# A change to a kernel

A Trainium2 kernel in raw Bass. Each change is traced through the code before it is run; then its result is given, and at the end why.

## The inputs

From the reference program:

~~~python
D_MODEL = 1024
BATCH = 1
SEQ = 512
DEPTH = 2
GRID_W = 64
CTX_LEN = 256
HEAD_DIM = 64
N_GROUPS = 4
GROUP_WIDTH = D_MODEL // N_GROUPS
MIX_WIDTH = N_GROUPS * GROUP_WIDTH
N_HEADS = GROUP_WIDTH // HEAD_DIM
N_KV_HEADS = N_HEADS // 2
KV_WIDTH = N_KV_HEADS * HEAD_DIM
WIN = 128
BLOCK = 128
NA_ROWS = 8
NA_COLS = 16
HGRN_CHUNK = 64
D_FF = 256 * ((8 * D_MODEL // 3 + 255) // 256)
CONV_W = 3
ROPE_BASE = 10000.0
ALPHA = (2 * DEPTH) ** 0.25
BETA = (8 * DEPTH) ** -0.25
EPS = 1e-6
IN_SPLIT = (GROUP_WIDTH, KV_WIDTH, KV_WIDTH,
            GROUP_WIDTH, KV_WIDTH, KV_WIDTH,
            GROUP_WIDTH, GROUP_WIDTH, GROUP_WIDTH, GROUP_WIDTH, GROUP_WIDTH,
            GROUP_WIDTH, GROUP_WIDTH, GROUP_WIDTH)
IN_WIDTH = sum(IN_SPLIT)
kernel_name = 'hybrid_parallel_groups_dit_block'
_drawn_inputs = setup_inputs
def setup_inputs(seed: int = 0) -> dict:
    key = jax.random.key(seed)
    ks = jax.random.split(key, 19)
    f32 = jnp.float32
    nrm = lambda k, shape, s: jax.random.normal(k, shape, f32) * s
    return {
        'x': nrm(ks[0], (BATCH, SEQ, D_MODEL), 1.0),
        'c': nrm(ks[1], (BATCH, D_MODEL), 1.0),
        'ctx': nrm(ks[2], (BATCH, CTX_LEN, D_MODEL), 1.0),
        'c_ctx': nrm(ks[3], (D_MODEL,), 1.0),
        'w_mod': nrm(ks[4], (DEPTH, D_MODEL, 6 * D_MODEL), 0.5 * D_MODEL ** -0.5),
        'b_mod': nrm(ks[5], (DEPTH, 6 * D_MODEL), 0.02),
        'w_in': nrm(ks[6], (DEPTH, D_MODEL, IN_WIDTH), D_MODEL ** -0.5),
        'w_out': nrm(ks[7], (DEPTH, MIX_WIDTH, D_MODEL), BETA * MIX_WIDTH ** -0.5),
        'ln_g': 1.0 + nrm(ks[8], (DEPTH, 2, D_MODEL), 0.02),
        'ln_b': nrm(ks[9], (DEPTH, 2, D_MODEL), 0.02),
        'attn_sink': nrm(ks[10], (DEPTH, N_HEADS), 1.0),
        'qk_norm': 1.0 + nrm(ks[11], (DEPTH, 2, HEAD_DIM), 0.02),
        'hgrn_lb_logits': nrm(ks[12], (2, DEPTH, GROUP_WIDTH), 1.0),
        'hgrn_onorm': 1.0 + nrm(ks[13], (DEPTH, GROUP_WIDTH), 0.02),
        'na_rpb': nrm(ks[14], (DEPTH, N_HEADS, 2 * NA_ROWS - 1, 2 * NA_COLS - 1), 0.1),
        'ffn_w_up': nrm(ks[15], (DEPTH, D_MODEL, 2 * D_FF), D_MODEL ** -0.5),
        'ffn_conv_w': nrm(ks[16], (DEPTH, CONV_W, 2 * D_FF), CONV_W ** -0.5),
        'ffn_conv_b': nrm(ks[17], (DEPTH, 2 * D_FF), 0.02),
        'ffn_w_down': nrm(ks[18], (DEPTH, D_FF, D_MODEL), BETA * D_FF ** -0.5),
    }
def setup_inputs(seed=0):
    import zlib
    import numpy as np
    out = dict(_drawn_inputs(seed))
    spreads = {}
    factors = {'ctx': 6.257,
     'c_ctx': 2.754,
     'b_mod': 5.721,
     'attn_sink': 64.0,
     'qk_norm': 8.0,
     'hgrn_lb_logits': 8.0,
     'hgrn_onorm': 47.695,
     'na_rpb': 64.0,
     'ffn_conv_b': 8.0}
    for name, (base, spread) in spreads.items():
        noise = np.random.default_rng([zlib.crc32(name.encode()), seed]).standard_normal(out[name].shape)
        drawn = base * np.exp(spread * noise) if base else spread * noise
        out[name] = jnp.asarray(drawn.astype(out[name].dtype))
    for name, factor in factors.items():
        out[name] = (out[name] * factor).astype(out[name].dtype)
    return out
~~~

## The kernel

This version passes the check below. Parts that the changes do not touch are left out, as marked.

~~~python
import concourse.bass as bass
from concourse import mybir
from contextlib import ExitStack
import math
D_MODEL, SEQ, CTX, DEPTH = 1024, 512, 256, 2
P = 128
KT = D_MODEL // P
TOK = SEQ + CTX
NLT, NCT = SEQ // P, CTX // P
NT = NLT + NCT
HEADS, HD = 4, 64
D_FF = 256 * ((8 * D_MODEL // 3 + 255) // 256)
FT = D_FF // P
# ... lines 14 to 17 left out
LEVELS = 7
# ... lines 19 to 34 left out
EARLY = 5
# ... lines 36 to 66 left out
    jobs, at = [], 0.0
# ... lines 68 to 74 left out
def weight_splits(l):
# ... lines 76 to 78 left out
    for key, _, at in jobs:
# ... lines 80 to 84 left out
    for at in own_slots:
        opening = max(jobs_at[at][0], jobs_at[at - 1][-1]) if at else -1
        behind[opening] = at + 1
    for at in range(own_slots[-1] + 2, len(order)):
        b, need = begin[at - 1], begin[at]
        for q in range(PIECES):
            i = b + 2 if order[at] == QD else b + 1 + (q // 2 if need >= b + 3 else 0)
# ... lines 92 to 98 stand in the diff
    for l in range(DEPTH):
        own, beside = mixer_jobs(l)
# ... lines 101 to 128 left out
        kind, l = key[:2]
# ... lines 130 to 141 left out
def hybrid_backbone(nc, weights, x, ctx_in, consts, masks, params, bias_d, ln_rows, kept, out):
# ... lines 143 to 150 left out
    def sem(name):
        return stack.enter_context(nc.semaphore(name))
    with stack:
        H = sb("H", NT * D_MODEL)
        X = sb("X", KT * TOK)
        U = sb("U", 21504)
        W = sb("W", 9984)
        WR = sb("WR", RING * SLOT)
        CN = sb("CN", 1024)
        MK = sb("MK", 2 * LEVELS * 64, u8)
        PR = sb("PR", 1312)
        MOD = sb("MOD", DEPTH * 96)
        SC = sb("SC", 104)
        ST = sb("ST", 4 * 32 + 64 + 64)
# ... lines 165 to 175 left out
        h3 = H[:, :].rearrange("p (t d) -> p t d", t=NT)
# ... lines 177 to 186 left out
        cq, ci = uview(0, 2, TOK), uview(1536, NT, 256)
# ... lines 188 to 202 left out
        lbl = PR[:, 464:472].rearrange("p (l e) -> p l e", l=DEPTH)
        qkn = PR[:, 472:728].rearrange("p (l w d) -> p l w d", l=DEPTH, w=2)
        onorm = PR[:, 728:1240].rearrange("p (l c) -> p l c", l=DEPTH)
        sinkv = PR[:, 1240:1248].rearrange("p (l h) -> p l h", l=DEPTH)
        scv = SC[:, 0:16].rearrange("p (k v) -> p k v", k=KT)
        lb4 = SC[:, 16:24].rearrange("p (l e) -> p l e", l=DEPTH)
        oml4 = SC[:, 24:32].rearrange("p (l e) -> p l e", l=DEPTH)
        lbt = SC[:, 32:48].rearrange("p (a e) -> p a e", a=4)
        cexp = SC[:, 48:64]
# ... lines 212 to 247 left out
        EX = [W[:, i * 1152:(i + 1) * 1152].rearrange("p (e t) -> p e t", e=9) for i in range(2)]
        QE = [W[:, 2304 + i * 1024:2304 + (i + 1) * 1024] for i in range(2)]
        QL = [q[:, P:].rearrange("p (m t) -> p m t", m=LEVELS) for q in QE]
        KE = [W[:, 4352 + i * 1024:4352 + (i + 1) * 1024].rearrange("p (e t) -> p e t", e=8) for i in range(2)]
        YB = [W[:, 6400 + i * 256:6400 + (i + 1) * 256] for i in range(2)]
        QK = [W[:, 6912 + i * 128:6912 + (i + 1) * 128] for i in range(4)]
        KB = [W[:, 7424 + i * 128:7424 + (i + 1) * 128] for i in range(4)]
        CB = [W[:, 7936 + i * 128:7936 + (i + 1) * 128] for i in range(2)]
        AT = [[W[:, 8192 + (2 * d + i) * 256:8192 + (2 * d + i + 1) * 256].rearrange("p (h t) -> p h t", h=2)
# ... lines 257 to 261 left out
        PT = [W[:, 3072 + i * 1536:3072 + (i + 1) * 1536] for i in range(2)]
        RB = [W[:, 6144 + i * 256:6144 + (i + 1) * 256] for i in range(2)]
        stat = ST[:, 0:128].rearrange("p (q s h) -> p q s h", q=4, s=8)
        lnp_of = lambda m: W[:, 1536:3584] if m % 2 else U[:, FT * TOK - 2048:FT * TOK]
# ... lines 266 to 271 left out
        bnb = ST[:, 0:96].rearrange("p (r c) -> p r c", r=6)
        ross = ST[:, 192:192 + 24]
        DEC = ST[:, 216:220]
        nsink = ST[:, 236:244].rearrange("p (l h) -> p l h", l=DEPTH)
        at = [W[:, 1536 + i * 768:1536 + (i + 1) * 768] for i in range(2)]
        vt = [W[:, 3072 + i * 768:3072 + (i + 1) * 768] for i in range(2)]
        sl = [W[:, 4608 + i * 768:4608 + (i + 1) * 768] for i in range(2)]
        w_arrived = [sem(f"w_arrived{r}") for r in range(RING + 1 + ENTRANCE)]
        consts_in = sem("consts_in")
        masks_in = sem("masks_in")
        h_in = sem("h_in")
        sc_ready = sem("sc_ready")
        e_lb = sem("e_lb")
# ... lines 285 to 287 left out
        out_stored = sem("out_stored")
        dve_step = sem("dve_step")
# ... lines 290 to 333 left out
        lnr = sem("lnr")
# ... lines 335 to 341 stand in the diff
        kd_in = sem("kd_in")
        fine = sem("fine")
        atd = sem("atd")
        o_sum = sem("o_sum")
# ... lines 346 to 368 left out
        acc_sum = sem("acc_sum")
# ... lines 370 to 378 stand in the diff
        conv_done = sem("conv_done")
        gate_ready = sem("gate_ready")
        hid_ready = sem("hid_ready")
        zeroed = sem("zeroed")
# ... lines 383 to 437 left out
        units = []
# ... lines 439 to 454 left out
        beside, pieces_at = {}, {}
# ... lines 456 to 556 left out
        tiles_before = [sum(tiles(l) for l, _ in res[:m]) for m in range(5)]
# ... lines 558 to 597 left out
        splits = [weight_splits(l) for l in range(DEPTH)]
# ... lines 599 to 626 left out
        def unit_end(l):
            us = [u for u in units if u.l <= l]
# ... lines 629 to 642 left out
        def restored_by(m):
            return sum(restored[:m])
        def turned(u, hh):
            return bank(2 + 2 * (u.g % 2) + hh)[:, LEVELS * 64:LEVELS * 64 + 64]
        def later(a, u, w):
            return a.rearrange("p (n f t) -> p n f t", f=2, t=w)[:, :, 1 - u.d, :]
        block = stack.enter_context(nc.Block())
        @block.sync
        def _(sp):
            for dst, src in ((PR[:, 0:1312], params), (CN[:, :], consts)):
                sp.dma_start(dst, src).then_inc(consts_in, 16)
            sp.dma_start(h3[:, 0:NLT, :], x.rearrange("(t p) d -> p t d", p=P)).then_inc(h_in, 16)
            for n, key in enumerate(STREAM):
                place, count, before = PLAN[n]
                if before is not None:
                    sp.wait_ge(*release[STREAM[before]])
                if n == MOD_FIRST + 2:
                    sp.dma_start(W[:, 0:2 * LEVELS * 64], masks).then_inc(masks_in, 16)
                    sp.dma_start(h3[:, NLT:NT, :], ctx_in.rearrange("(t p) d -> p t d", p=P)).then_inc(h_in, 16)
                if place == 0 and key[0] == "in" and key[1] > 0 and STREAM[before][1] < key[1]:
                    sp.wait_ge(acc_sum, 2 * tiles_before[2 * key[1]])
# ... lines 664 to 671 stand in the diff
                place, count, _ = PLAN[SLOT_AT[key]]
# ... lines 673 to 687 left out
            def mod_sums(mac, out4):
                pe.wait_ge(mac_done, mac - (24 + EARLY - MOD_FIRST))
# ... lines 690 to 809 left out
            def project(l, j, piece):
                if piece == 0:
                    if j.freed:
                        pe.wait_ge(job_act, j.freed)
                    pe.wait_ge(in_low, pieces_to(l, j.order, PIECES - 1))
                    con = j.b if j.kind == "feat" else 2 * j.a >= NLT
                    if con:
                        pe.wait_ge(x_ctx, KT * (l + 1))
                    pe.wait_ge(xl_pool, POOL_K * (2 * l + 1 + con))
                    pe.wait_ge(xl_dve, (KT - POOL_K) * (2 * l + 1 + con))
                if j.kind == "tok":
                    i, ks = piece // 2, range(4 * (piece % 2), 4 * (piece % 2) + 4)
                else:
                    i, ks = 0, range(2 * piece, 2 * piece + 2)
                for k in ks:
                    for n, (wl, xl) in enumerate(((False, False), (True, False), (False, True))):
                        mm = job_product(j, i, k, wl, xl, start=(k == 0 and n == 0), stop=(k == KT - 1 and n == 2))
                if piece < PIECES - 1:
                    return
                mm.then_inc(job_sum, 1)
                for n in j.mods:
                    mod_columns(n)
                for q in j.turns:
                    pe.wait_ge(roped, q.r + 1)
                    if q.r >= 1:
                        pe.wait_ge(qk_in, q.r)
                    tb = bank(7)
                    r3 = rot[q.r % 2].rearrange("p (i c) -> p i c", i=2)
                    if q.slot in (QA, QB):
                        for g in range(2):
                            for i in range(2):
                                mm = pe.transpose(tb[:, g * 256 + i * P:g * 256 + (i + 1) * P],
                                                  r3[:, i, g * P:(g + 1) * P], ident)
                    else:
                        for i in range(2):
                            mm = pe.transpose(tb[:, i * P:(i + 1) * P], r3[:, i, 0:P], ident)
                    mm.then_inc(rot_tp, 1)
            def hgrn(l):
                us = units_of[l]
# ... lines 849 to 852 left out
                def score_maps(u):
                    par = u.g % 2
                    pe.wait_ge(qe, u.no + 1)
                    pe.wait_ge(zeroed, l + 2)
# ... lines 857 to 862 left out
                    mm.then_inc(maps, 1)
# ... lines 864 to 868 left out
                def outputs(u):
# ... lines 870 to 872 left out
                    if u.no >= 1:
# ... lines 874 to 880 stand in the diff
                            pe.wait_ge(s_new, prev.ns + 1)
                        pe.matmul(ob[:, P:P + 2], QK[u.g % 4], sel, start=True, stop=True)
# ... lines 883 to 888 left out
                        mm.then_inc(o_sum, 1)
# ... lines 890 to 892 left out
                for i in range(len(us) + 1):
                    if i < len(us):
                        u = us[i]
                        pe.wait_ge(ke, u.g + 1)
                        if i >= 2:
                            if us[i - 2].out:
                                pe.wait_ge(atd, us[i - 2].no + 1)
                            if us[i - 2].state:
                                pe.wait_ge(kd_in, us[i - 2].ns + 1)
                        if u.out:
# ... lines 903 to 911 stand in the diff
                pe.wait_ge(job_act, jobs_of[l][-1].after[0])
# ... lines 913 to 1081 left out
            def ffn_up(l):
                us = ups_of[l]
# ... lines 1084 to 1099 left out
            for l in range(DEPTH):
                if l > 0:
                    pe.wait_ge(acc_read, 2 * tiles_before[2 * l])
# ... lines 1103 to 1107 left out
                pe.wait_ge(acc_read, 2 * tiles_before[2 * l + 1])
# ... lines 1109 to 1111 left out
            pe.wait_ge(acc_read, 2 * tiles_before[2 * DEPTH])
        @block.scalar
        def _(act):
            steps = [0]
            def step(ins):
                steps[0] += 1
                ins.then_inc(act_step, 1)
                act.wait_ge(act_step, steps[0])
            act.wait_ge(consts_in, 32)
            act.activation(SC[:, 0:16], cvec, ACT.Silu).then_inc(sc_ready, 1)
            act.wait_ge(dve_step, 2)
            act.activation(cexp[:, 8:16], cexp[:, 0:8], ACT.Exp).then_inc(e_lb, 1)
            def copy_mod(n):
                act.wait_ge(mod_prod, n + 1)
                if n >= 4:
                    act.wait_ge(mod_sum, n - 3)
                act.activation(modrow[:, n % 4, :], mod_bank(n)[:, 0:256], ACT.Copy).then_inc(mod_copied, 1)
# ... lines 1129 to 1131 left out
            def high_weights(l, at, q):
                place, count, _ = PLAN[SLOT_AT["in", l, ORDERS[l][at], 0]]
                if q == 0:
                    act.wait_ge(w_arrived[place], 16 * count)
                    if at >= 2:
                        act.wait_ge(job_sum, last_sum[l, at - 2])
                    elif l > 0 and at == 1:
                        act.wait_ge(acc_sum, 2 * tiles_before[2 * l])
                    if ORDERS[l][at] == QD:
                        act.wait_ge(roped, rope_end(l) - 1)
                    if ORDERS[l][at] == KD:
                        act.wait_ge(roped, rope_end(l))
                        act.wait_ge(rot_tp, rope_end(l))
                act.activation(high_piece(l, at, q), raw_piece(WR, l, at, q), ACT.Copy).then_inc(in_high, 1)
# ... lines 1146 to 1189 left out
            def take_projections(l, js):
                dest = {QC: lambda a: cq[:, a, :], FCF: lambda a: cz[0][:, a, :], FCB: lambda a: cz[1][:, a, :],
                        QD: lambda a: qT["D"][:, a, :], KD: lambda a: kT["D"][:, a, :]}
                tok_dest = {IC: ci, GC: cg, VD: vv["D"]}
                for n_j, j in enumerate(js):
                    if j.kind == "mod":
                        copy_mod(MOD_FIRST + j.mac - 1)
                    else:
                        act.wait_ge(job_sum, j.sum)
                        ps3 = bank(j.bank).rearrange("p (i c) -> p i c", i=2)
                        if j.kind == "feat":
                            lo, hi = (0, SEQ) if j.b == 0 else (SEQ, TOK)
                            func, sc = {QC: (ACT.Silu, 1.0), FCF: (ACT.Exp, -1.0), FCB: (ACT.Exp, -1.0)}.get(
                                j.slot, (ACT.Copy, 1.0))
                            ins = act.activation(dest[j.slot](j.a)[:, lo:hi], bank(j.bank)[:, 0:hi - lo], func, scale=sc)
                        elif j.rope:
                            if j.slot in (KVA, KVB):
                                v = vv["A" if j.slot == KVA else "B"]
                                act.activation(v[:, 2 * j.a:2 * j.a + 2, :], ps3[:, :, P:], ACT.Copy)
                            if j.r >= 3:
                                act.wait_ge(roped, j.r - 2)
                            ins = act.activation(raw_of(j), bank(j.bank), ACT.Copy)
                        else:
                            ins = act.activation(tok_dest[j.slot][:, 2 * j.a:2 * j.a + 2, :], ps3,
                                                 ACT.Silu if j.slot == GC else ACT.Copy)
                        ins.then_inc(job_act, 1)
                    if js is own_of[l]:
                        if l == 0 and j.kind != "mod" and j.sum == 3:
                            for k in range(KT):
                                high_context(l, k)
                        if n_j in splits[l][0]:
                            for q in range(PIECES):
                                high_weights(l, splits[l][0][n_j], q)
                    for q in j.turns:
                        act.wait_ge(rot_tp, q.r + 1)
                        grp = "A" if q.slot in (QA, KVA) else "B"
                        tb = bank(7)
                        cols = slice(q.a * 256, q.a * 256 + 256)
                        if q.slot in (QA, QB):
                            ins = act.activation(qT[grp][:, :, cols], tb.rearrange("p (g t) -> p g t", g=2), ACT.Copy)
                        else:
                            ins = act.activation(kT[grp][:, 0, cols], tb[:, 0:256], ACT.Copy)
                        ins.then_inc(qk_in, 1)
            def hgrn(l):
                us = units_of[l]
                act.preload_act_table_set("natural_log_exp_and_others")
                for i in range(-3, len(us)):
                    if 0 <= i + 3 < len(us):
# ... lines 1238 to 1244 stand in the diff
                        act.wait_ge(subs, u.g + 1)
                        if u.g >= 2:
# ... lines 1247 to 1252 stand in the diff
                        if u.out:
                            for m in range(ACT_LEVELS):
                                w = P >> m
                                for n in range(P // w):
                                    ref = n * w + w // 2 - 1 + u.d
                                    act.activation(E[:, 1 + m, n * w:(n + 1) * w], cb[:, n * w:(n + 1) * w], ACT.Abs,
                                                   bias=cb[:, ref:ref + 1], scale=-1.0)
                            step(act.activation(E[:, 1 + ACT_LEVELS:8, :], E[:, 1 + ACT_LEVELS:8, :], ACT.Abs))
                            act.activation(E[:, 0, :], cb, ACT.Exp)
# ... lines 1262 to 1268 stand in the diff
                        if u.out:
                            act.wait_ge(fine, u.no + 1)
# ... lines 1271 to 1310 left out
            def attention(l):
                au = atts_of[l]
                for i in range(len(au) + 2):
                    for c in chunks_at[l, i]:
# ... lines 1315 to 1317 left out
                        if c.kind == "p":
                            if c.a.r - au[0].r >= 2:
                                act.wait_ge(o_pv, c.a.r - 1)
                            dst = PT[c.a.r % 2][:, c.lo * P:c.hi * P]
                        elif c.kind == "scan":
                            dst = x3[:, 4 + c.a, c.lo * P:c.hi * P]
                        else:
                            if c.a.quad - au[0].quad >= 2:
                                act.wait_ge(o_norm, c.a.quad - 1)
                            dst = RB[c.a.quad % 2]
# ... lines 1328 to 1356 left out
            def gates(m):
# ... lines 1358 to 1362 left out
                if i == 0:
# ... lines 1364 to 1366 left out
                    act.dma_start(lnp_of(m), ln_rows[m].partition_broadcast(P)).then_inc(ln_in, 16)
                else:
                    act.wait_ge(up_sum, 2 * FT * (l + 1))
                for q in k_tiles[m][2 - i:]:
                    if q.i == 2 + i:
                        if i == 1:
                            act.wait_ge(hid_ready, FT * (l + 1))
                        if m == 3:
                            act.dma_start(lnp_of(m), ln_rows[m].partition_broadcast(P)).then_inc(ln_in, 16)
# ... lines 1376 to 1379 left out
                if i == 0:
                    act.wait_ge(*before_up(l))
                    for u in ups_of[l][:2]:
# ... lines 1383 to 1394 stand in the diff
            def ffn(l):
# ... lines 1396 to 1403 left out
                for n_u, u in enumerate(real):
                    jg = FT * l + u.j
                    dst = (at, vt)[u.half][jg % 2]
# ... lines 1407 to 1414 left out
                    act.activation(dst[:, 0:n], PS[u.pos][:, 0:n], ACT.Identity, bias=convp[:, l, 3, jj:jj + 1],
                                   scale=convp[:, l, 1, jj:jj + 1]).then_inc(base_ready, 1)
# ... lines 1417 to 1422 left out
            for l in range(DEPTH):
                modulate(2 * l)
                take_projections(l, own_of[l])
                hgrn(l)
                attention(l)
                gates(2 * l)
# ... lines 1429 to 1438 stand in the diff
            def mark(ins):
                steps[0] += 1
                ins.then_inc(dve_step, 1)
            def step(ins):
                mark(ins)
                dve.wait_ge(dve_step, steps[0])
            dve.wait_ge(consts_in, 32)
            dve.memset(cond.rearrange("p k c -> p (k c)"), 0.0).then_inc(zeroed, 1)
            dve.tensor_reduce(pick, ident.rearrange("p (j c) -> p c j", j=4)[:, 0:2, :], AX, ALU.add)
            dve.wait_ge(sc_ready, 1)
            dve.wait_ge(zeroed, 1)
            dve.tensor_copy(cond[:, :, 0:2], scv).then_inc(cond_ready, 1)
            step(dve.tensor_tensor(lbt[:, 0, :], lbl[:, 0, :], lbl[:, 1, :], ALU.max))
            step(dve.tensor_tensor(cexp[:, 0:8].rearrange("p (l e) -> p l e", l=2), lbl,
                                   lbt[:, 0:1, :].broadcast_to([P, 2, 4]), ALU.subtract))
            dve.wait_ge(e_lb, 1)
            e2 = cexp[:, 8:16].rearrange("p (l e) -> p l e", l=2)
            step(dve.tensor_tensor(lbt[:, 1, :], e2[:, 0, :], e2[:, 1, :], ALU.add))
            step(dve.reciprocal(lbt[:, 1, :], lbt[:, 1, :]))
            step(dve.tensor_tensor(e2, e2, lbt[:, 1:2, :].broadcast_to([P, 2, 4]), ALU.mult))
            step(dve.tensor_tensor(lb4[:, 0, :], e2[:, 0, :], e2[:, 0, :], ALU.subtract))
            step(dve.tensor_tensor(lbt[:, 2, :], e2[:, 0, :], e2[:, 1, :], ALU.add))
            step(dve.tensor_tensor(lb4[:, 1, :], lbt[:, 2, :], e2[:, 0, :], ALU.subtract))
            step(dve.tensor_scalar(oml4, lb4, -1.0, 1.0, ALU.mult, ALU.add))
            dve.memset(ones, 1.0)
            dve.memset(zcol, 0.0)
            dve.tensor_scalar(nsink, sinkv, -1.0, None, ALU.mult)
            step(dve.memset(sel, 0.0))
            dve.memset(sel[0:64, 0:1], 1.0)
            step(dve.memset(sel[64:P, 1:2], 1.0))
            dve.memset(mhalf, -0.5).then_inc(halves, 1)
            def mod_macs(key, mac):
# ... lines 1471 to 1475 left out
                for k in range(KT):
# ... lines 1477 to 1484 left out
                    if k < KT - 1:
                        dve.wait_ge(dve_step, steps[0])
# ... lines 1487 to 1513 left out
            def modulate(m):
                l, j0, with_ctx = stages[m]
                scale = lambda k, v: mod3[:, l, j0 + 8 + k, v:v + 1]
# ... lines 1517 to 1594 left out
            def rotate(j):
# ... lines 1596 to 1605 left out
                if j.slot in (QB, KVB):
# ... lines 1607 to 1615 left out
                    dst = ro.rearrange("p (i h d) -> p i h d", i=2, d=HD)[:, :, 0:heads, :] if plain else src4
# ... lines 1617 to 1629 left out
                for i in range(2):
# ... lines 1631 to 1639 left out
                    for f in range(2):
                        ins = dve.tensor_tensor(b5[:, :, :, f, :], s5[:, :, :, 1 - f, :],
                                                t5[:, :, f, :].unsqueeze(1).broadcast_to([P, heads, 2, HD // 4]), ALU.mult)
                        mark(ins)
                dve.wait_ge(dve_step, steps[0])
                for i in range(2):
                    o = ro[:, i * 256:i * 256 + heads * HD]
                    ins = dve.tensor_tensor(o, o, rb[i][:, 0:heads * HD], ALU.add)
# ... lines 1648 to 1653 stand in the diff
                for j in own_of[l]:
                    if j.kind == "mod":
                        continue
                    for n in j.mods:
                        dve.wait_ge(mod_sum, n + 1)
                        mod_out(n // 24, n % 24, mod_bank(n)[:, 256:260])
                    if j.is_e:
                        forget(j)
                    if pending:
                        rotate(pending.pop())
                    if j.rope:
                        square_heads(j)
                        pending.append(j)
                    if j.slot == GC:
                        dve.wait_ge(job_act, j.after[0])
                        for i in range(2):
                            g = cg[:, 2 * j.a + i, :]
                            dve.tensor_tensor(g, g, onorm[:, l, :], ALU.mult)
                assert not pending
            def forget(j):
                lo, hi = (0, SEQ) if j.b == 0 else (SEQ, TOK)
# ... lines 1675 to 1678 left out
                step(dve.tensor_scalar(z, z, 1.0, None, ALU.add))
                step(dve.reciprocal(z, z))
                dve.tensor_scalar(z, z, oml4[:, j.l, e:e + 1], lb4[:, j.l, e:e + 1], ALU.mult,
# ... lines 1682 to 1688 stand in the diff
                    if 0 <= i + 2 < len(us):
                        u = us[i + 2]
                        E, cb, ln = EX[u.g % 2], CB[u.g % 2], YB[u.g % 2]
                        dve.wait_ge(lnr, u.g + 1)
                        if u.g >= 2:
                            dve.wait_ge(expd, u.g - 1)
                            dve.wait_ge(ke, u.g - 1)
# ... lines 1696 to 1701 stand in the diff
                        if not u.out:
                            scan.then_inc(subs, 1)
                        else:
                            step(scan)
# ... lines 1706 to 1713 left out
                    nxt = us[i + 1] if 0 <= i + 1 < len(us) and us[i + 1].out else None
                    cur = us[i] if 0 <= i < len(us) and us[i].out else None
                    if nxt:
# ... lines 1717 to 1725 stand in the diff
                        dve.wait_ge(expd, u.g + 1)
                        dve.wait_ge(yk, u.g + 1)
                        if u.g >= 2:
                            w = units[u.g - 2]
                            if w.out:
                                dve.wait_ge(maps, w.no + 1)
                            if w.state:
                                dve.wait_ge(kdt, w.ns + 1)
                        lo = 0 if u.out else 7
                        dve.tensor_tensor(KE[u.g % 2][:, lo:8, :], EX[u.g % 2][:, 1 + lo:9, :],
                                          KB[u.g % 4].unsqueeze(1).broadcast_to([P, 8 - lo, P]), ALU.mult).then_inc(ke, 1)
                    if cur:
                        u = cur
                        if u.no >= 2:
                            dve.wait_ge(o_sum, u.no - 1)
                        dve.wait_ge(maps, u.no + 1)
# ... lines 1742 to 1828 left out
            def attention(l):
# ... lines 1830 to 1878 left out
                for i in range(len(au) + 3):
# ... lines 1880 to 1892 left out
                    for c in chunks_at.get((l, i), []):
                        if c.eng == "dve":
# ... lines 1895 to 1897 left out
                            dve.tensor_copy(PT[c.a.r % 2][:, c.lo * P:c.hi * P],
                                            bank(4 + c.n % 3)[:, 0:(c.hi - c.lo) * P]).then_inc(pt_dve, 1)
# ... lines 1900 to 1905 left out
            def low_tile(m, q):
# ... lines 1907 to 1909 left out
                dve.tensor_tensor(low, (x3, g3)[i][:, q.k, 0:tiles(l) * P], high, ALU.subtract).then_inc(acts_low, 1)
            def residual(m):
                l, i = res[m]
                nt, tb = tiles(l), tiles_before[m]
                lnp = lnp_of(m)
                def centre(t):
                    step(dve.scalar_tensor_tensor(h3[:, t, :], h3[:, t, :], bnb[:, t, 12:13], lnp[:, 0:1024], ALU.subtract,
# ... lines 1917 to 1924 stand in the diff
                        low_tile(m, q)
                    for t in range(nt):
# ... lines 1927 to 1944 left out
                        b = bnb[:, t, :]
                        stats = dve.bn_stats(b[:, 6 * n:6 * n + 6], hs)
                        mark(stats)
                        if n == 1:
# ... lines 1949 to 1958 stand in the diff
            def ffn(l):
                segs = ((0, SEQ), (SEQ, TOK)) if has_ctx(l) else ((0, SEQ),)
                dve.wait_ge(x_low, KT * (l + 1))
                if has_ctx(l):
                    dve.wait_ge(xc_low, KT)
                mods = [u for u in ups_of[l] if u.kind == "mod"]
# ... lines 1965 to 2000 left out
        def _(pool):
            steps = [0]
            def step(ins):
                steps[0] += 1
                ins.then_inc(pool_step, 1)
                pool.wait_ge(pool_step, steps[0])
# ... lines 2007 to 2018 left out
            def hgrn(l):
                us = units_of[l]
# ... lines 2021 to 2033 left out
                for i in range(-3, len(us)):
                    if 0 <= i + 3 < len(us):
# ... lines 2036 to 2038 left out
                        pool.wait_ge(e_in, 8 * l + 4 * u.d + (2 if u.t < NLT else 0) + u.b + 1)
                        if u.g >= 2:
                            pool.wait_ge(subs, u.g - 1)
# ... lines 2042 to 2062 stand in the diff
                    head_roots(beside[l, i])
                n = 2 * tiles(l) * 2
                pool.wait_ge(ro_sq, 2 * (l + 1))
                step(pool.tensor_scalar(ross[:, 0:n], ross[:, 0:n], 1.0 / HD, EPS, ALU.mult, ALU.add))
# ... lines 2067 to 2069 left out
            def low_weights(l, at, q):
                pool.wait_ge(in_high, pieces_to(l, at, q))
                pool.tensor_tensor(raw_piece(WL, l, at, q), raw_piece(WR, l, at, q), high_piece(l, at, q),
                                   ALU.subtract).then_inc(in_low, 1)
# ... lines 2074 to 2087 left out
            def low_rows(m, q):
                pool.wait_ge(tile_high, 2 * q.q + 2)
                high, low = split_parts(q, tiles(res[m][0]))[1]
                pool.tensor_tensor(low, rows_of(q), high, ALU.subtract).then_inc(rows_low, 1)
            def layer_norm(m):
# ... lines 2093 to 2097 left out
                    for u in ups_of[l][:2]:
                        low_part(u)
# ... lines 2100 to 2112 stand in the diff
                                   ALU.subtract).then_inc(w_low, 1)
            def restore(m, t):
# ... lines 2115 to 2188 left out
def kernel(x, c, ctx, c_ctx, w_mod, b_mod, w_in, w_out, ln_g, ln_b, attn_sink, qk_norm, hgrn_lb_logits,
# ... lines 2190 to 2193 left out
    A = np.asarray
# ... lines 2195 to 2199 left out
    for n, (kind, l, i, g) in enumerate(STREAM):
        if kind == "up":
            w = w_up[l].reshape(KT, P, 2, FT, P)[:, :, :, i, :].transpose(1, 0, 2, 3)
        elif kind in ("mod", "in"):
# ... lines 2204 to 2216 left out
    lbl = per(A(hgrn_lb_logits)).transpose(0, 2, 1, 3)
    params = np.concatenate([q.reshape(P, -1) for q in (
        cv, per(A(b_mod)), per(conv), lbl, every(A(qk_norm)), every(A(hgrn_onorm)), every(A(attn_sink)),
        np.stack([per(A(ln_g).reshape(2 * DEPTH, D_MODEL)), per(A(ln_b).reshape(2 * DEPTH, D_MODEL))], 2))], 1)
# ... lines 2221 to 2240 left out
~~~

## The check

Each version is built for the chip and then run in the instruction-level simulator with its race detector on. The run must end, and the outputs must be finite and agree with the reference within bounds. A version can fail by a data race, a semaphore race, a deadlock, NaN or inf, wrong values, a read of memory that it has not written, or a refusal by the build. The simulator fills memory that was never written with NaN and refuses most reads of bytes that still belong to an earlier tile. The race detector takes semaphore waits and drains, with what follows from them, as order. Queue order serves between TensorE's matmuls and transposes, except in the row-tile case below; on another engine it does not order a compute instruction's write after an earlier compute instruction's read, whatever the distance. It also counts as data races, when nothing orders them, two engines on one PSUM bank and 32-partition quadrant, reads included; two matmuls from different row tiles of one tiling mode into one bank and quadrant; and two Pool instructions in which different Q7 cores both read or both write the same 16 partitions, the cores being counted from each operand's start partition. A wait on an engine's compute instruction covers its earlier compute instructions. Most reads of SBUF or PSUM bytes last written under another tensor's name are refused, padding included.

## Change 1, to the kernel above

~~~diff
--- before.py
+++ after.py
@@ -92,7 +92,7 @@
             late.setdefault(i, []).append((at, q))
     return behind, late
 def mods_behind(j):
-    return int(0 < j <= 24 - EARLY)
+    return int(1 < j <= 25 - EARLY)
 def uses():
     u = [("mod", 0, i, 0) for i in MOD_ORDER]
     u.insert(MOD_FIRST // 2, ("in", 0, ORDERS[0][0], 0))
@@ -335,7 +335,7 @@
         subs = sem("subs")
         expd = sem("expd")
         qe = sem("qe")
-        qk_made = sem("qk_made")
+        q_state = sem("q_state")
         ke = sem("ke")
         maps = sem("maps")
         kdt = sem("kdt")
@@ -370,9 +370,6 @@
         acc_read = sem("acc_read")
         bn_ready = sem("bn_ready")
         rstd_ready = sem("rstd_ready")
-        third_normed = sem("third_normed")
-        third_scaled = sem("third_scaled")
-        third_done = sem("third_done")
         ln_done = sem("ln_done")
         up_sum = sem("up_sum")
         base_ready = sem("base_ready")
@@ -664,8 +661,8 @@
                 half = key[0] == "down" and key[3] == DN_GROUPS - 1 and FT % KDN
                 cols = (FT % KDN) * 512 if half else SLOT
                 sp.dma_start(places[place][:, 0:cols], weights[n, :, 0:cols]).then_inc(w_arrived[place], 16)
-            sp.wait_ge(third_done, 1)
-            sp.dma_start(out[2 * P:3 * P, :], h3[:, 2, :]).then_inc(out_stored, 16)
+            sp.wait_ge(ln_done, tiles_before[3] + NLT)
+            sp.dma_start(out[3 * P:4 * P, 0:512], h3[:, 3, 0:512]).then_inc(out_stored, 16)
         @block.tensor
         def _(pe):
             def slot(key):
@@ -874,7 +871,7 @@
                         pe.wait_ge(o_out, u.no)
                     if u.out:
                         ob = bank(6)
-                        pe.wait_ge(qk_made, u.no + 1)
+                        pe.wait_ge(q_state, u.no + 1)
                         pe.wait_ge(atd, u.no + 1)
                         if u.step >= 1:
                             prev = [w for w in us if w.d == u.d and w.b == u.b and w.step == u.step - 1][0]
@@ -903,9 +900,13 @@
                             score_maps(u)
                         if u.state:
                             turn_keys(u)
+                    here = pieces_at[l, i]
+                    ahead = int(1 <= i < len(us) and len(here) >= 2)
+                    for j, q in here[:ahead]:
+                        project(l, j, q)
                     if i >= 1:
                         outputs(us[i - 1])
-                    for j, q in pieces_at[l, i]:
+                    for j, q in here[ahead:]:
                         project(l, j, q)
             def attention(l):
                 au = atts_of[l]
@@ -1238,7 +1239,12 @@
                         u = us[i + 3]
                         act.wait_ge(yk, u.g + 1)
                         act.activation(YB[u.g % 2], YB[u.g % 2], ACT.Ln).then_inc(lnr, 1)
-                    take_projections(l, beside.get((l, i - 1), []))
+                    if i == -2:
+                        for at, q in splits[l][1].get(-1, []):
+                            high_weights(l, at, q)
+                        take_projections(l, beside[l, -2])
+                    elif i >= 0:
+                        take_projections(l, beside[l, i - 1])
                     if 0 <= i + 2 < len(us):
                         u = us[i + 2]
                         last = (P - 1, 0)[u.d]
@@ -1247,6 +1253,7 @@
                             act.wait_ge(ke, u.g - 1)
                         if u.g >= 2 and units[u.g - 2].out:
                             act.wait_ge(qe, units[u.g - 2].no + 1)
+                            act.wait_ge(q_state, units[u.g - 2].no + 1)
                         if u.ns >= 4:
                             act.wait_ge(s_new, u.ns - 3)
                         E, cb = EX[u.g % 2], CB[u.g % 2]
@@ -1262,7 +1269,7 @@
                             act.activation(E[:, 1:8, :], E[:, 1:8, :], ACT.Exp, scale=-1.0)
                         act.activation(DEC[:, u.g % 4:u.g % 4 + 1], cb[:, last:last + 1], ACT.Exp)
                         act.activation(E[:, 8, :], cb, ACT.Exp, bias=cb[:, last:last + 1], scale=-1.0).then_inc(expd, 1)
-                    for at, q in splits[l][1].get(i, []):
+                    for at, q in splits[l][1].get(i, []) if i >= 0 else []:
                         high_weights(l, at, q)
                     if i >= 0:
                         u = us[i]
@@ -1383,12 +1390,12 @@
                         high_part(u)
                 for t in range(tiles(l)):
                     b = bnb[:, t, :]
-                    if m < 3 or t == 2:
+                    if m < 3:
                         act.wait_ge(rstd_ready, tiles_before[m] + t + 1)
                         step(act.activation(b[:, 15:16], b[:, 12:13], ACT.Copy, scale=b[:, 14:15]))
                         step(act.activation(b[:, 15:16], b[:, 15:16], ACT.Copy, scale=-1.0))
                         act.activation(h3[:, t, :], h3[:, t, :], ACT.Identity, bias=b[:, 15:16],
-                                       scale=b[:, 14:15]).then_inc(ln_done if m < 3 else third_normed, 1)
+                                       scale=b[:, 14:15]).then_inc(ln_done, 1)
                         if m == 1 and t < NLT:
                             act.wait_ge(ln_done, tiles_before[m] + t + 1)
                             act.dma_start(kept[t * P:(t + 1) * P, :], h3[:, t, :]).then_inc(h_kept, 16)
@@ -1429,10 +1436,12 @@
                 modulate(2 * l + 1)
                 ffn(l)
                 gates(2 * l + 1)
-            for n, t in enumerate((0, 1, 3)):
-                act.wait_ge(ln_done, tiles_before[3] + n + 1)
+            for t in range(NLT - 1):
+                act.wait_ge(ln_done, tiles_before[3] + t + 1)
                 act.dma_start(out[t * P:(t + 1) * P, :], h3[:, t, :]).then_inc(out_stored, 16)
-            act.wait_ge(out_stored, 16 * NLT)
+            act.wait_ge(ln_done, tiles_before[3] + NLT + 1)
+            act.dma_start(out[3 * P:4 * P, 512:1024], h3[:, 3, 512:1024]).then_inc(out_stored, 16)
+            act.wait_ge(out_stored, 16 * (NLT + 1))
         @block.vector
         def _(dve):
             steps = [0]
@@ -1648,6 +1657,7 @@
                 ins.then_inc(roped, 1)
             def project(l):
                 pending = []
+                dve.memset(W[:, 8192:9728], 0.0).then_inc(zeroed, 1)
                 if l == 0:
                     dve.wait_ge(masks_in, 16)
                     step(dve.tensor_copy(MK[:, :], W[:, 0:2 * LEVELS * 64]))
@@ -1682,7 +1692,6 @@
                                   ALU.add).then_inc(e_in, 1)
             def hgrn(l):
                 us = units_of[l]
-                dve.memset(W[:, 8192:9728], 0.0).then_inc(zeroed, 1)
                 dve.wait_ge(zeroed, l + 2)
                 waiting = []
                 for i in range(-2, len(us) + 1):
@@ -1696,6 +1705,7 @@
                             dve.wait_ge(subs, u.g)
                             if units[u.g - 2].out:
                                 dve.wait_ge(qe, units[u.g - 2].no + 1)
+                                dve.wait_ge(q_state, units[u.g - 2].no + 1)
                         r = slice(None, None, 1 - 2 * u.d)
                         scan = dve.tensor_tensor_scan(cb[:, r], ln[:, 0:P][:, r], ln[:, P:2 * P][:, r], 0.0,
                                                       ALU.add, ALU.add)
@@ -1717,9 +1727,9 @@
                         u = nxt
                         dve.wait_ge(expd, u.g + 1)
                         if u.no >= 2:
-                            dve.wait_ge(o_sum, u.no - 1)
-                        dve.tensor_tensor(QE[u.g % 2].rearrange("p (e t) -> p e t", e=8), EX[u.g % 2][:, 0:8, :],
-                                          cq[:, u.b, u.t * P:(u.t + 1) * P].unsqueeze(1).broadcast_to([P, 8, P]),
+                            dve.wait_ge(maps, u.no - 1)
+                        dve.tensor_tensor(QL[u.g % 2], EX[u.g % 2][:, 1:8, :],
+                                          cq[:, u.b, u.t * P:(u.t + 1) * P].unsqueeze(1).broadcast_to([P, LEVELS, P]),
                                           ALU.mult).then_inc(qe, 1)
                     if 0 <= i + 1 < len(us):
                         u = us[i + 1]
@@ -1917,8 +1927,10 @@
                                                   ALU.mult))
                 def normalise(t):
                     dve.wait_ge(rstd_ready, tb + t + 1)
-                    dve.scalar_tensor_tensor(h3[:, t, :], h3[:, t, :], bnb[:, t, 14:15], lnp[:, 1024:2048], ALU.mult,
-                                             ALU.add).then_inc(ln_done, 1)
+                    for lo in ((0, 512) if t == NLT - 1 else (0,)):
+                        hi = lo + 512 if t == NLT - 1 else 1024
+                        dve.scalar_tensor_tensor(h3[:, t, lo:hi], h3[:, t, lo:hi], bnb[:, t, 14:15], lnp[:, 1024 + lo:1024 + hi],
+                                                 ALU.mult, ALU.add).then_inc(ln_done, 1)
                 ahead = len(k_tiles[m]) // 2 + 4
                 for n in range(2):
                     for q in k_tiles[m][2 - i:ahead] if n == 0 else k_tiles[m][ahead:]:
@@ -1949,10 +1961,9 @@
                             dve.wait_ge(dve_step, steps[0])
                             step(dve.bn_aggr(b[:, 12:14], b[:, 0:12]))
                             dve.tensor_scalar(b[:, 14:15], b[:, 13:14], EPS, None, ALU.add).then_inc(bn_ready, 1)
-                            if m == 3 and t % 2 == 0:
-                                centre(t // 2)
-                            elif m == 3:
-                                normalise(t // 2)
+                        elif m == 3 and t >= 1:
+                            centre(t - 1)
+                            normalise(t - 1)
                 if m == 3:
                     centre(3)
                     normalise(3)
@@ -2042,21 +2053,25 @@
                         if u.g >= 4:
                             pool.wait_ge(ke, u.g - 3)
                             if units[u.g - 4].out:
-                                pool.wait_ge(qk_made, units[u.g - 4].no + 1)
+                                pool.wait_ge(q_state, units[u.g - 4].no + 1)
                         pool.tensor_scalar(y[:, 0:P], f, 2.0 ** -60, None, ALU.max)
                         step(pool.tensor_scalar(y[:, P:2 * P], f, 2.0 ** -60, 2.0 ** 60, ALU.min, ALU.mult))
                         pool.tensor_scalar(y[:, P:2 * P], y[:, P:2 * P], 2.0 ** -63, None, ALU.max)
                         pool.tensor_scalar(KB[u.g % 4], f, -1.0, 1.0, ALU.mult, ALU.add).then_inc(yk, 1)
+                    for at, q in splits[l][1].get(-1 if i == -2 else i - 1, []) if i else []:
+                        low_weights(l, at, q)
                     if 0 <= i + 1 < len(us):
                         u = us[i + 1]
                         if u.out:
                             pool.wait_ge(yk, u.g + 1)
                             if u.g >= 4 and units[u.g - 4].out:
                                 pool.wait_ge(o_sum, units[u.g - 4].no + 1)
-                            pool.tensor_tensor(QK[u.g % 4], cq[:, u.b, u.t * P:(u.t + 1) * P], KB[u.g % 4],
-                                               ALU.mult).then_inc(qk_made, 1)
-                    for at, q in splits[l][1].get(i - 1, []):
-                        low_weights(l, at, q)
+                            pool.tensor_tensor(QK[u.g % 4], cq[:, u.b, u.t * P:(u.t + 1) * P], KB[u.g % 4], ALU.mult)
+                            pool.wait_ge(expd, u.g + 1)
+                            if u.no >= 2:
+                                pool.wait_ge(o_sum, u.no - 1)
+                            pool.tensor_tensor(QE[u.g % 2][:, 0:P], EX[u.g % 2][:, 0, :],
+                                               cq[:, u.b, u.t * P:(u.t + 1) * P], ALU.mult).then_inc(q_state, 1)
                     head_roots(beside.get((l, i - 2), []))
                 assert max(splits[l][1]) < len(us) - 1, splits[l][1]
                 for i in (len(us) - 2, len(us) - 1):
@@ -2100,13 +2115,7 @@
                 for t in range(nt):
                     b = bnb[:, t, :]
                     pool.wait_ge(bn_ready, tb + t + 1)
-                    if m == 3 and t == 3:
-                        pool.wait_ge(third_normed, 1)
-                        pool.tensor_tensor(h3[:, 2, :], h3[:, 2, :], lnp_of(m)[:, 0:1024], ALU.mult).then_inc(third_scaled, 1)
                     pool.tensor_tensor(b[:, 14:15], b[:, 14:15], mhalf[:, 0:1], ALU.pow).then_inc(rstd_ready, 1)
-                if m == 3:
-                    pool.wait_ge(third_scaled, 1)
-                    pool.tensor_tensor(h3[:, 2, :], h3[:, 2, :], lnp_of(m)[:, 1024:2048], ALU.add).then_inc(third_done, 1)
             def low_part(u):
                 pool.wait_ge(w_high, u.c + 1)
                 pool.tensor_tensor(ws5[:, u.c % 2, 1], half_slot(u), ws5[:, u.c % 2, 0],
~~~

### Trace

1. The hunks in order.
 - `mods_behind`: the interval 1..19 becomes 2..20.
 - `qk_made` is renamed `q_state`; `third_normed`, `third_scaled` and `third_done` go.
 - SP's last store: columns 0:512 of tile 3, after `ln_done`.
 - PE: the `outputs` wait is renamed; one projection piece may precede `outputs`.
 - ACT hgrn: beside jobs of key -2 and splits of key -1 move to i=-2; a `q_state` wait is added before EX is rewritten.
 - ACT gates and tail: no m=3 normalising; three whole-tile stores and one half store.
 - DVE: the memset of W[8192:9728] moves to the start of `project`; a `q_state` wait is added; QL replaces full QE, with a `maps` wait.
 - DVE residual: tiles 0..3 are all done here, the last in two halves.
 - Pool hgrn: `low_weights` moves up; Pool writes QE columns 0:128. Pool layer_norm loses tile 2.

2. Mod counts. EARLY=5 gives 1..19 before and 2..20 after, 19 jobs each time. The weight stream could shift by a position, but the consumer of `mods_behind` is left out. The total agrees, and the printed lines go no further.

3. Does `ln_done` add up? For m<3, ACT adds one per tile, reaching `tiles_before[3]`. For m=3 DVE adds one each for tiles 0, 1, 2 and two for tile 3, NLT+1=5 in all. ACT waits for +1, +2, +3 before tiles 0, 1, 2; SP waits for +4 before columns 0:512 of tile 3; ACT waits for +5 before columns 512:1024. While SP reads the first half, DVE may write only the second, so the bytes are disjoint. `out_stored` receives 1 store from SP and 4 from ACT, 80 in all, and `16 * (NLT + 1)` is 80. Closed.

4. Final normalising. With n==0: t=1 gives `centre(0)`, `normalise(0)`; t=2 gives tile 1; t=3 gives tile 2; after the loop comes tile 3. Each tile is done once. `centre` ends in `step`, so its write has landed before `normalise` reads it. The mean in column 12 came from a stepped `bn_aggr` one tile earlier. Pool raises `rstd_ready` from `bn_ready` alone now, with no third-tile wait between, so DVE's wait is met. In the halves, `lnp[:, 1024 + lo:1024 + hi]` runs 1024:1536 and 1536:2048, right for beta. The `ln_in` wait is in lines left out, but the first `centre` now comes later than before, so it needs nothing earlier. The removed semaphores leave no printed user: ACT, Pool and SP lose all their lines.

5. QE split. `QL` is `q[:,P:]` with m=7, t=128: 896 columns. `EX[:,1:8,:]` is 7 rows and cq is broadcast to [P,7,128], so the shapes agree. Pool writes [P,128] from EX row 0 and cq, all SBUF fp32 operands starting at partition 0, which is legal on Pool; each Q7 core keeps its own 16 partitions. The two writes meet at column 128 without overlap.

6. Do the readers of those halves wait? `score_maps` waits for `qe` (QL). `outputs` waits for `q_state` at u.no+1, attached to the second Pool product; a wait on it covers the earlier QK product as well. Closed for both reads.

7. Write after read on QE. DVE writes QL for us[i+1] in iteration i. The earlier user of that parity is us[i-1], whose `maps` DVE already awaited as `cur` in iteration i-1; the explicit `maps` wait at u.no-1 agrees. Pool's column block is read in `outputs`, and Pool waits for `o_sum` at u.no-1, unit no-2. Could a unit without output shift the parity so that no-1 used the same half? With out, non-out, out, the wait would be one short. The unit list is left out; `prev` is indexed by direction, block and step, which fits pairs of b=0,1. A skipped pair leaves parity and no-2 aligned. The removed DVE wait had exactly this count, so the gap is not a new one as far as printed.

8. Write after read on EX, KB and QK. ACT rewrites EX[g%2] after `ke`, `qe` and the new `q_state` of g-2. DVE's subtraction before `subs` has the same. Pool rewrites KB[g%4] after `ke` at g-3 and its own `q_state` of g-4. QK keeps its `o_sum` of g-4. Closed.

9. Can Pool's new `expd` wait close a cycle? Pool iteration i waits for `expd` of us[i+1], made by ACT in i-1. That needs `yk` of us[i+2] (Pool i-1), `subs` of us[i+1] (DVE i-1) and `q_state` of us[i-1] (Pool i-2). All are earlier. At the first trip, i=-1, us[0] needs ACT i=-2.

10. ACT at i=-2 now takes `beside[l,-2]` before `expd` of us[0]. If PE made those jobs inside its loop it would first wait for `ke` of us[0], a cycle. The PE loop starts at i=0, and three lines just before it (890 to 892) are left out; a key of -2 has to be projected ahead of a loop starting at 0, or belong to a later trip. The lines cannot be read. ACT keys stay complete: -2 at i=-2, -1 at i=0, then i-1.

11. Split keys. `late` uses b+1 or b+2; with the first b at -2 the least is -1. ACT handles -1 at i=-2 and keys of 0 and up at i>=0. Pool handles -1 at i=-2, nothing at i=0, then i-1. Each piece is handled once. At key -1 ACT waits for the job sum of slot at-2, an own slot, projected already.

12. PE's piece ahead of `outputs(us[i-1])`, with Pool iteration i now waiting for `o_sum` of us[i-1]. Does that piece need something Pool does after this wait? Its `in_low` needs split keys up to i-1, since pieces are split before their slot begins; Pool handles key i-1 in iteration i, and the hunk moved it ahead of the `o_sum` wait. Its `job_act` may need ACT iteration i, which needs `yk` of us[i+3], also ahead of the wait. The remaining case is a last piece with `j.turns`, which waits for `roped`; roots of `beside[l,i-2]` come at the end of Pool iteration i. A turn that close behind its job would hang, and the schedule of turns is left out. Nothing printed shows such a turn.

13. The early memset. `zeroed` is 1 from cond, then l+2 after each project; DVE and PE wait for l+2, so the counts agree. Who uses W[8192:9728] before? The users whose place in `W` is printed are the AT buffers. attention's PT ends at 6144, RB at 6656, at/vt/sl at 6144, lnp at 3584 and masks at 896. AT reads of layer 0 ended before attention. During projection the raw, rotation and split-weight buffers also serve jobs beside hgrn, so they cannot share AT. The down-projection row parts lie in lines left out; their PE reads precede the `acc_sum` on which the norm feeding layer 1 rests.

14. PSUM. `outputs` uses bank 6, turns bank 7, jobs their own banks; only TensorE order changes between a piece and outputs, and no row-tile change is printed. No second engine joins a bank.

15. Weighing. Counts, shapes, values and semaphore totals close. What stays open is possible, not shown: a hang by early `beside[l,-2]` or a turn in the leading piece, then an overlap under the early memset. The riskiest new access is Pool's write of `QE[u.g % 2][:, 0:P]`, closed by `pool.wait_ge(o_sum, u.no - 1)` before and `pe.wait_ge(q_state, u.no + 1)` after. The forecast is a pass, with deadlock as the main alternative.

Verdict before the run: it passes the check (chance of passing: 72 in 100).

### Result

The version deadlocked.

~~~text
DeadlockException: Deadlock detected!
simulate(): machine quiescent with 22 timeline(s) still parked — deadlock:
  core 0 I-13395: parked on SemWait { wait: SyncWait { sync_type: semaphore, id: 148, ant_name: Some("acts_low"), wait_mode: sem_ge_imm, wait_value: Some(103), wait_reg: None }, receive_overhead_ns: 12 }
  core 0 I-17184: parked on SemWait { wait: SyncWait { sync_type: semaphore, id: 150, ant_name: Some("tile_used"), wait_mode: sem_ge_imm, wait_value: Some(77), wait_reg: None }, receive_overhead_ns: 4 }
  core 0 I-22052: parked on SemWait { wait: SyncWait { sync_type: semaphore, id: 198, ant_name: Some("rstd_ready"), wait_mode: sem_ge_imm, wait_value: Some(17), wait_reg: None }, receive_overhead_ns: 7 }
  core 0 I-23721: parked on SemWait { wait: SyncWait { sync_type: semaphore, id: 147, ant_name: Some("tile_high"), wait_mode: sem_ge_imm, wait_value: Some(218), wait_reg: None }, receive_overhead_ns: 35 }
[cut]
~~~

## Trying a fix

I-22052 waits for `rstd_ready` at 17, which is `tb + t + 1` for t=0 of m=3 if `tiles_before[3]` is 16: DVE in `normalise(0)`. The change hung `elif m == 3 and t >= 1:` on `if n == 1:`, so that call comes at n=0, t=1. Pool raises `rstd_ready` to 17 only after `bn_ready` reaches 17, and DVE raises that only in its n=1 pass, behind this wait. The `acts_low` 103 wait is likely PE's for low tiles that DVE makes at n=1; `tile_used` 77 and `tile_high` 218 are likely ACT and Pool stalled behind it. A repair must centre and normalise tile t-1 after its `bn_aggr` and `bn_ready`. The n=1 branch is the right place: n=0 would also overwrite `h3` before its second half is summed.

~~~diff
--- before.py
+++ after.py
@@ -1962,7 +1962,7 @@
                             step(dve.bn_aggr(b[:, 12:14], b[:, 0:12]))
                             dve.tensor_scalar(b[:, 14:15], b[:, 13:14], EPS, None, ALU.add).then_inc(bn_ready, 1)
-                        elif m == 3 and t >= 1:
-                            centre(t - 1)
-                            normalise(t - 1)
+                            if m == 3 and t >= 1:
+                                centre(t - 1)
+                                normalise(t - 1)
                 if m == 3:
                     centre(3)
~~~

At n=1, tile t-1 has its stepped mean and its `bn_ready` before `normalise(t - 1)` waits, so Pool can answer. Passes t=1, 2, 3 handle tiles 0, 1, 2 and the tail handles tile 3, so `ln_done` still gains five. The `ln_in` wait, left out, likely precedes the old n=1 `centre(0)` and so this later one. The hang lay in the last residual, so both mixers were passed; a race or wrong values hidden until now remain the risk. Chance of passing: 86 in 100.

The patched version passed the check.

The pass confirms the cure: DVE now raises `bn_ready` for the tile ahead of its wait for `rstd_ready`, so Pool can raise that count, and the tail is kept. It does not confirm which engines held the other three waits that the message prints, a guess at left-out lines, as are the `ln_in` placement and the second half of `h3` being summed at n=1. The run tested the hunks together, proving none alone, and the version was not run on a chip. The patch gives up normalising in the n=0 pass, which could not work.

## Why change 1 failed

The code gives the rule: an in-order queue must not wait for another engine's increment that depends on a later increment of its own. Before the change, the `m == 3` calls stood inside `if n == 1:`, behind `bn_aggr` and the increment of `bn_ready`, and that nesting protected them. A chip would hang too; the Trainium skill's page "Debugging Trainium Hangs" names unsatisfiable semaphore waits as a usual cause.

The trace in hindsight. Step 4 is where the trace went wrong. It wrote "With n==0: t=1 gives `centre(0)`, `normalise(0)`", yet treated the statistics of a tile as finished one tile earlier. "The mean in column 12 came from a stepped `bn_aggr` one tile earlier" is false: at n=0 no `bn_aggr` of this residual has run. "DVE's wait is met" fails for the same reason.

"The first `centre` now comes later than before" is also false. The removed call ran at n=1, t=0; the new one ran at n=0, t=1, which is earlier. The printed nesting and the indentation of the `elif` show all of this.

Step 15 therefore ranked the wrong deadlocks. The patched version passed without a change to the `hgrn` lines that steps 10 and 12 suspected, or to the early memset of step 13.

To carry over. When a call that waits is moved to another branch inside nested loops, write out the outer and inner trips, find the trip in which the same engine raises the increment on which the awaited one depends, and see that it comes before the wait.
